# A change to a kernel

A Trainium2 kernel in Tile. Each change is traced through the code before it is run; then its result is given, and at the end why.

## The inputs

From the reference program:

~~~python
D_MODEL = 1024
BATCH = 1
SEQ = 512
DEPTH = 1
CHUNK = 64
MAX_STREAM_CHUNKS = 64
POOL_WINDOWS = (2, 4, 8, 16)
POOL_GROUPS = len(POOL_WINDOWS)
D_POOL = D_MODEL // 2
POOL_GW = D_POOL // POOL_GROUPS
D_CONV = D_MODEL // 2
CONV_WIDTH = 31
N_HEADS = 8
QK_NOPE = 64
QK_ROPE = 32
V_HEAD = 64
Q_LORA = 384
KV_LORA = 256
ROPE_THETA = 10000.0
Q_BLOCK = 128
N_BRANCH = 3
OFF_CONV = D_POOL
OFF_Q = OFF_CONV + 2 * D_CONV
OFF_KV = OFF_Q + Q_LORA
OFF_KR = OFF_KV + KV_LORA
OFF_GATE = OFF_KR + QK_ROPE
D_IN = OFF_GATE + N_BRANCH * D_MODEL
IN_SPLITS = (OFF_CONV, OFF_Q, OFF_KV, OFF_KR, OFF_GATE)
N_EXPERTS = 16
N_GROUPS = 4
EXPERTS_PER_GROUP = N_EXPERTS // N_GROUPS
TOPK_GROUPS = 1
TOP_K = 2
D_EXPERT = 512
MOE_BLOCK = 128
D_PLE = 256
DEEPNORM_ALPHA = (2 * DEPTH) ** 0.25
DEEPNORM_BETA = (8 * DEPTH) ** -0.25
LN_EPS = 1e-5
RMS_EPS = 1e-6
kernel_name = 'hybrid_pool_conv_mla_moe_deepnorm'
~~~

The reference program's inputs, by name, type and shape:

~~~text
x: float32 [1, 512, 1024]
p: float32 [1, 1, 512, 256]
positions: int32 [1, 512]
ln_in_g: float32 [1024]
ln_in_b: float32 [1024]
w_in: float32 [1, 1024, 5280]
b_gate: float32 [1, 3, 1024]
pool_w: float32 [1, 4, 128, 128]
pool_scale: float32 [1, 512]
pool_proj: float32 [1, 512, 1024]
conv_dw: float32 [1, 31, 512]
conv_b: float32 [1, 512]
conv_ln_g: float32 [1, 512]
conv_ln_b: float32 [1, 512]
conv_proj: float32 [1, 512, 1024]
q_norm_g: float32 [1, 384]
w_uq: float32 [1, 384, 768]
kv_norm_g: float32 [1, 256]
w_ukv: float32 [1, 256, 1024]
mla_proj: float32 [1, 512, 1024]
w_out: float32 [1, 1024, 1024]
ln1_g: float32 [1, 1024]
ln1_b: float32 [1, 1024]
w_router: float32 [1024, 16]
router_bias: float32 [16]
exp_w_up: float32 [1, 16, 1024, 1024]
exp_w_down: float32 [1, 16, 512, 1024]
ple_proj: float32 [1, 256, 1024]
ple_gate: float32 [1, 1024, 1024]
ln2_g: float32 [1, 1024]
ln2_b: float32 [1, 1024]
~~~

## The kernel

This version passes the check below. Parts that the changes do not touch are left out, as marked.

~~~python
import itertools
import math
from collections import deque
from contextlib import ExitStack
import concourse.bass as bass
import concourse.tile as tile
from concourse import mybir
from concourse._compat import with_exitstack
from concourse.masks import make_identity
F32 = mybir.dt.float32
F32R = mybir.dt.float32r
BF = mybir.dt.bfloat16
I32 = mybir.dt.int32
AF = mybir.ActivationFunctionType
OP = mybir.AluOpType
AX = mybir.AxisListType
PSUM = bass.MemoryType.PSUM
DRAM = bass.MemoryType.DRAM
P = 128
T = 512
D = 1024
KD = D // P
NT = T // P
NH = 8
E = 16
F = 512
CW = 31
ALPHA = 2.0 ** 0.25
LN_EPS = 1e-5
RMS_EPS = 1e-6
OFF_CONV = 512
OFF_Q = 1536
OFF_GATE = 2208
D_IN = 5280
PLO = (0, 240, 512)
HALF = 512
NEG = -1e30
NU = 13
NV = 10
NR = 8
NS = 7
# ... lines 42 to 44 left out
LA = 3
TAP_LAG = 3
GB_AT = 11
COUNT_AT = 9
FINAL = ('dp', 'dp', 'dp', 'dd')
def sl(i, n=P):
    return slice(i * n, (i + 1) * n)
@with_exitstack
def trunk_kernel(ctx: ExitStack, tc: tile.TileContext, a, out, dbg=None):
    nc = tc.nc
    dbg = dbg or {}
    def pool(stack, name, side="left", **kw):
        return stack.enter_context(tc.tile_pool(name=name, bufs=1, side=side, reuse_waits="tile", **kw))
    const = pool(ctx, "const")
    small = pool(ctx, "small")
    ring = pool(ctx, "ring")
# ... lines 61 to 63 left out
    pers = pool(ctx, "pers")
    gen = pool(mix, "gen")
    right = pool(mrg, "right", side="right")
    h_d = dram.tile([T, D], F32, name="h_d")
    h1_d = dram.tile([T, D], F32, name="h1_d")
    mg_d = dram.tile([D, T], F32, name="mg_d")
    th_d = dram.tile([D, T], F32, name="th_d")
    acc_d = dram.tile([T + P, D], F32, name="acc_d")
    def unit(name, shape, dt=F32R):
        return gen.tile([P] + list(shape), dt, name=name, tag="u", bufs=NU)
    def punit(name, shape, dt=F32R):
        return pers.tile([P] + list(shape), dt, name=name, tag="v", bufs=NV)
    def runit(name, shape, dt=F32R):
        return right.tile([P] + list(shape), dt, name=name, tag="r", bufs=NR)
    def wide(name, n=T, dt=F32):
        return gen.tile([P, n], dt, name=name, tag="s", bufs=NS)
    def keep2k(name, n=T, dt=F32):
        return gen.tile([P, n], dt, name=name, tag="zc", bufs=6)
    def tiny(name, n, bufs=3, dt=F32):
        return small.tile([P, n], dt, name=name, bufs=bufs)
    def acc(name):
        return psum.tile([P, 512], F32, name=name, tag="acc", bufs=4)
    def trp(name, dt=F32):
        return psum.tile([P, 512], dt, name=name, tag="tr", bufs=2)
    def rows(v, i0, n):
        return bass.AP(tensor=v.tensor, offset=v.offset + i0 * P, ap=[[P, n], [1, P]])
    def bcast(v, off, n):
        return bass.AP(tensor=v.tensor, offset=v.offset + off, ap=[[0, P], [1, n]])
    def tok(v, tt, n, w):
        return bass.AP(tensor=v.tensor, offset=v.offset + tt * P * w, ap=[[w, P], [1, n]])
    def wsrc(v, off, ld, nk, ncol):
        return bass.AP(tensor=v.tensor, offset=v.offset + off, ap=[[ld, P], [P * ld, nk], [1, ncol]])
    last_dve = [None]
    def split(raw, hi, lo, scale=None):
        if scale is None:
            nc.scalar.activation(hi, raw, AF.Copy)
            last_dve[0] = nc.vector.tensor_tensor(out=lo, in0=raw, in1=hi.bitcast(F32), op=OP.subtract)
        else:
            nc.scalar.activation(hi, raw, AF.Copy, scale=scale)
            last_dve[0] = nc.vector.scalar_tensor_tensor(out=lo, in0=raw, scalar=scale, in1=hi.bitcast(F32),
                                           op0=OP.mult, op1=OP.subtract)
    def mm3(o, lhs, rhs, first, last):
        nc.tensor.matmul(o, lhs[0], rhs[0], start=first, stop=False)
        nc.tensor.matmul(o, lhs[0], rhs[1], start=False, stop=False)
        nc.tensor.matmul(o, lhs[1], rhs[0], start=False, stop=last)
    ALL = slice(None)
    def pair(hl, *idx):
        return hl[0][idx], hl[1][idx]
    chunks = []
    ready, hls = {}, {}
    def want(key, name, off, ld, nk, ncol, alloc=None, gains=None):
        chunks.append((key, name, off, ld, nk, ncol, alloc, gains))
# ... lines 116 to 118 left out
    def raw_tile(key, shape):
        return gen.tile([P] + shape, F32, name="raw", tag="raw", bufs=3)
    def next_hl(nk, ncol):
        return [ring.tile([P, nk, ncol], F32R, name=n, tag=n, bufs=3) for n in ("whi", "wlo")]
    def emit_raw(i=None, alloc=None):
        i = len(raws) if i is None else i
        key, name, off, ld, nk, ncol = chunks[i][:6]
        pad = E if key[:2] == ("pg", 0) else 0
        raw = (alloc or raw_tile)(i, [nk, pad + ncol])
        if pad:
            nc.sync.dma_start(raw[:, :, :E], wsrc(a["w_router"], key[2] * 4 * P * E, E, nk, E))
        nc.sync.dma_start(raw[:, :, pad:], wsrc(a[name], off, ld, nk, ncol))
        raws[i] = raw
# ... lines 132 to 153 left out
    def take(key, ahead=2):
        i = next(i for i, c in enumerate(chunks) if c[0] == key)
        while emitted[0] < min(i + 1 + ahead, half_chunks):
            emit_chunk()
        while len(raws) < min(i + 4, half_chunks):
            emit_raw()
        return ready.pop(key)
    def junk(n):
        return gen.tile([P, D], BF, name="jk", tag="fa", bufs=1)[:, :n]
# ... lines 163 to 176 left out
    def norm_apply(x, g, b, stats, step, parts=1):
        for i in range(parts):
            c = sl(i, D // parts)
            nc.vector.scalar_tensor_tensor(out=x[:, c], in0=x[:, c], scalar=stats[step], in1=(g, b)[step][:, c],
                                           op0=(OP.add, OP.mult)[step], op1=(OP.mult, OP.add)[step])
    def load_gb(g, b, alloc, queue=nc.sync):
        r = []
        for n, v in (("lng", g), ("lnb", b)):
            t = alloc(n, [D], F32)
            queue.dma_start(t, bcast(v, 0, D))
            r.append(t)
        return r
    def dump(name, tt, src):
        if name in dbg:
            nc.gpsimd.dma_start(dbg[name][sl(tt), :], src)
    xt = []
    def load_x(tt):
        x = punit("xt", [D], F32)
        nc.sync.dma_start(x, tok(a["x"], tt, D, D))
        xt.append(x)
# ... lines 197 to 206 left out
    ident = const.tile([P, P], F32, name="ident")
    make_identity(nc, ident)
    def spin(n):
        if n:
            o = acc("spin")
            for i in range(n):
                nc.tensor.matmul(o, zb[:, :P], zb, start=True, stop=True)
    W = [int(w) for w in '21,1'.split(',')]
    spin(W[0])
    mhalf = const.tile([P, 8], F32, name="mhalf")
    nc.vector.memset(mhalf, -0.5)
    warm = small.tile([P, 1], F32, name="warm", bufs=1)
# ... lines 219 to 229 left out
    def want_qkv(hf):
        want(("uq", hf, 0), "w_uq", 384 * hf, 768, 2, 384, gains=[("q_norm_g", 0), ("q_norm_g", 1)])
        want(("uq", hf, 1), "w_uq", 384 * hf + 2 * P * 768, 768, 1, 384, gains=[("q_norm_g", 2)])
        if hf == 0:
            want_early("q")
        else:
            want_early1("q")
        want(("ukv", hf), "w_ukv", 512 * hf, D, 2, 512, gains=[("kv_norm_g", 0), ("kv_norm_g", 1)])
    EARLY = ['p2', 'q']
    def want_gate(br, m):
        want(("gl", br, m), "w_in", OFF_GATE + br * D + P * m, D_IN, KD, P)
    EARLY1 = []
    def want_early1(ev):
        for i, e in enumerate(EARLY1):
            if e == ev:
                want_gate(1, i)
    def want_early(ev):
        for i, e in enumerate(EARLY):
            if e == ev:
                want_gate(0, i)
    def want_gates(br, proj):
        n = (len(EARLY), len(EARLY1), 0)[br]
        for m in range(KD):
            if m + n < KD:
                want_gate(br, m + n)
            if proj and m % 2 == 0:
                want(("pj", br, m // 2), proj, P * m, D, 4, 256)
# ... lines 257 to 274 left out
    PLK = (4, 3)
    def want_ple(q):
        n = PLO[q + 1] - PLO[q]
        nk = PLK[q]
        for j in range((KD + nk - 1) // nk):
            want(("pg", q, j), "ple_gate", PLO[q] + nk * j * P * D, D, min(nk, KD - nk * j), n)
        want(("pp", q), "ple_proj", PLO[q], D, 2, n)
    def want_expert(part, e):
        nk = KD if part == "xu" else 4
        for k in range(nk):
            want((part, e, k), {"xu": "exp_w_up", "xd": "exp_w_down"}[part], (e * nk + k) * P * D, D, 1, D)
    def want_down(e):
        want_expert("xd", e)
# ... lines 288 to 296 left out
    def late_tile(nk, ncol):
        return [pers.tile([P, nk, ncol], F32R, name=n, tag="v", bufs=NV) for n in ("lhi", "llo")]
    want(("lp",), "ple_proj", HALF, D, 2, HALF, alloc=late_tile)
    for q in range(4):
        want(("lg", q), "ple_gate", HALF + 2 * q * P * D, D, 2, HALF, alloc=late_tile)
    N_LAST = 6
    for ch in 'w23':
# ... lines 304 to 307 left out
    def new_T(name, alloc):
        return [[alloc(f"{name}{s}{q}", [2, T]) for q in range(KD // 2)] for s in range(2)]
    def kT_of(hl, k, cols):
        return hl[0][k // 2][:, k % 2, cols], hl[1][k // 2][:, k % 2, cols]
    def transpose_split(src, tt, hl, banks):
        for q in range(4):
            pp = banks[q]("tp")
            for k in range(2):
                nc.tensor.transpose(pp[:, sl(k)], src[:, sl(2 * q + k)], ident)
            split(pp[:, :256].rearrange("p (k c) -> p k c", k=2), hl[0][q][:, :, sl(tt)], hl[1][q][:, :, sl(tt)])
    def w_in_tile(o, w, cols=ALL):
        for k in range(KD):
            mm3(o[:, cols], pair(w, ALL, k, ALL), kT_of(hT, k, cols), k == 0, k == KD - 1)
    first = {}
    def spare(name):
        return psum.tile([P, 512], F32, name=name, tag="sc", bufs=2)
    PM = 1
# ... lines 325 to 338 left out
    FC = [int(c) for c in '113']
# ... lines 340 to 343 left out
        tt = int(w[1])
# ... lines 345 to 361 left out
    vr = gen.tile([64, P], F32, name="vr", tag="s", bufs=NS)
# ... lines 363 to 370 left out
    dwr = gen.tile([32, 512], F32, name="dwr", tag="s", bufs=NS)
    nc.sync.dma_start(dwr[:CW, :], bass.AP(tensor=a["conv_dw"].tensor, offset=a["conv_dw"].offset,
                                              ap=[[512, CW], [1, 512]]))
    pos_i = gen.tile([P, NT], I32, name="pos_i", bufs=1)
    nc.sync.dma_start(pos_i, bass.AP(tensor=a["positions"].tensor, offset=a["positions"].offset,
                                       ap=[[1, P], [P, NT]]))
    vec = gen.tile([P, nvec], F32, name="vec", bufs=1)
# ... lines 378 to 380 left out
    vhalf = gen.tile([P, nvec], F32, name="vhalf", bufs=1)
    nc.vector.tensor_scalar(vhalf, vec, 0.5, None, op0=OP.mult)
    dw = gen.tile([P, 4, 32], F32, name="dw", bufs=1)
# ... lines 384 to 388 left out
    def vcol(name, i, half=False):
        c = vo[name] + i
        return (vhalf if half else vec)[:, c:c + 1]
    def conv_tile(key):
        if key in first:
            return first[key][0]
        ps = acc("c1")
        w_in_tile(ps, take(key))
        return ps
# ... lines 398 to 411 left out
    TN = [[int(c) for c in w] for w in '3642 2400 35967845 54468546 11 01201300'.split()]
    tap_it = taps()
    plan = []
    CN = 2
    def tap(n):
        plan.append((last_dve[0], n))
        if len(plan) > 3:
            do_tap()
    def do_tap():
        d, n = plan.pop(0)
        with tc.issue_after(d.ins):
            for _ in range(n):
                next(tap_it, None)
# ... lines 425 to 434 left out
        for tt in range(NT):
# ... lines 436 to 457 left out
    def zero_acc(zr):
        nc.gpsimd.memset(zr, 0.0)
        nc.gpsimd.dma_start(acc_d[sl(NT), :].rearrange("p (n c) -> p n c", n=2),
                            zr[:, None, :].to_broadcast([P, 2, 512]))
    zero_acc(wide("zr"))
    posf = gen.tile([P, NT], F32, name="posf", bufs=1)
    nc.vector.tensor_copy(posf, pos_i)
    invf = gen.tile([P, 16], F32, name="invf", bufs=1)
    for j in range(16):
        nc.gpsimd.memset(invf[:, j:j + 1], float(10000.0 ** (-j / 16.0)))
    angles = wide("angles").rearrange("p (s t i) -> p s t i", s=8, t=NT)
    ang = angles[:, 0]
    for tt in range(NT):
# ... lines 471 to 488 left out
    cos2 = gen.tile([P, NT, 2, 16], F32, name="cos2", bufs=1)
    sin2 = gen.tile([P, NT, 2, 16], F32, name="sin2", bufs=1)
# ... lines 491 to 494 left out
    def rope(o, x, tt, n):
        c = cos2[:, tt:tt + 1]
        s = sin2[:, tt:tt + 1]
        if n > 1:
            c = c.to_broadcast([P, n, 2, 16])
            s = s.to_broadcast([P, n, 2, 16])
        ta = gen.tile([P, n, 2, 16], F32, name="ropea", tag=f"ropea{n}", bufs=2)
        tb = gen.tile([P, n, 2, 16], F32, name="ropeb", tag=f"ropeb{n}", bufs=2)
        nc.vector.tensor_tensor(out=ta, in0=x, in1=c, op=OP.mult)
        nc.vector.tensor_tensor(out=tb, in0=x, in1=s, op=OP.mult)
        nc.vector.tensor_tensor(out=o[:, :, 0, :], in0=ta[:, :, 0, :], in1=tb[:, :, 1, :], op=OP.add)
        nc.vector.tensor_tensor(out=o[:, :, 1, :], in0=ta[:, :, 1, :], in1=tb[:, :, 0, :], op=OP.add)
    rcnt = gen.tile([P, 16], F32, name="rcnt", bufs=1)
# ... lines 508 to 513 left out
    krot = gen.tile([P, NT, 1, 2, 16], F32, name="krot", bufs=1)
# ... lines 515 to 535 left out
    def latents_T(tt, latq, latk):
        for k in range(5):
            pp = trp("tl")
            src = latq[:, sl(k)] if k < 3 else latk[:, sl(k - 3)]
            nc.tensor.transpose(pp[:, :P], src, ident)
            split(pp[:, :P], cT[k][:, 0, sl(tt)], cT[k][:, 1, sl(tt)])
    lat = latents(0)
    for tt in range(NT):
# ... lines 544 to 547 left out
    def gate(br, m):
        ps = acc("gl")
        w_in_tile(ps, take(("gl", br, m)))
        th = wide("th")
        nc.scalar.activation(th, ps, AF.Tanh, scale=0.5, bias=vcol("b_gate", br * KD + m, True))
        return th
    ths = {}
    def gate1(m):
        nc.gpsimd.dma_start(th_d[sl(m), :], gate(1, m))
    def early1(ev):
        for j, e in enumerate(EARLY1):
            if e == ev:
                gate1(j)
    def early(ev):
        for j, e in enumerate(EARLY):
            if e == ev:
                ths[j] = gate(0, j)
# ... lines 565 to 586 left out
    def pool_map(g):
        ps = acc("pg")
        mm3(ps, pair(pw, ALL, g, ALL), (mh[0][g // 2][:, g % 2, :], mh[1][g // 2][:, g % 2, :]), True, True)
        split(ps, pm[0][g // 2][:, g % 2, :], pm[1][g // 2][:, g % 2, :], vcol("pool_scale", g))
    QA = 1
    KVS = [int(c) for c in '']
    KR = 0
    PG = 2
# ... lines 595 to 602 left out
    def k_rope():
        pp = trp("tkr")
        for tt in range(NT):
            nc.tensor.transpose(pp[:32, sl(tt)], krot[:, tt].rearrange("p n s i -> p (n s i)"), ident)
        for j in range(2):
            split(pp[:32, None, :].to_broadcast([32, 2, T]), kT[j][0][64:96], kT[j][1][64:96])
# ... lines 609 to 612 left out
        def to_T(src, dst, tt):
            for j in range(2):
                pp = trp("tqk")
                for h in range(2):
                    nc.tensor.transpose(pp[:96, sl(h)], src[:, 2 * j + h, :], ident)
                split(pp[:96, :256].rearrange("p (h c) -> p h c", h=2), dst[j][0][:96, :, sl(tt)],
                      dst[j][1][:96, :, sl(tt)])
# ... lines 620 to 634 left out
        def k_heads(j):
            pk = acc("uk")
            for k in range(2):
                mm3(pk, pair(wkv, ALL, k, sl(j)), (cT[3 + k][:, 0, :], cT[3 + k][:, 1, :]), k == 0, k == 1)
            for h in range(2):
                split(pk[64 * h:64 * h + 64, :], kT[j][0][:64, h, :], kT[j][1][:64, h, :])
        def v_heads(tt):
            pv = acc("uv")[:, :256]
            for k in range(2):
                mm3(pv, (cT[3 + k][:, 0, sl(tt)], cT[3 + k][:, 1, sl(tt)]), pair(wkv, ALL, k, sl(1, 256)), k == 0, k == 1)
            for j in range(2):
                split(pv[:, sl(j)].rearrange("p (h c) -> p h c", h=2), v[j][:, tt, :, 0, :], v[j][:, tt, :, 1, :])
        for tt in range(NT):
# ... lines 648 to 662 left out
    def attend(t, h, qp):
# ... lines 664 to 668 left out
        if j == 0 and qp == 0:
            fas[h // 2] = gen.tile([P, T], F32, name="fa", tag="fa", bufs=1)
        fa = fas[h // 2]
        nk = 2 * qp + 2
        ph = [[gen.tile([P, 2, 256], F32R, name=f"pT{s}", tag="pt", bufs=5) for s in range(2)] for _ in range(qp + 1)]
        for s in range(2):
            nc.gpsimd.memset(ph[qp][s][:, 1, 0:P].bitcast(F32), 0.0)
        for qb in (2 * qp, 2 * qp + 1):
            n = P * (qb + 1)
            nn = max(n, 256)
            ps = psum.tile([P, 512], F32, name="sc", tag="sc", bufs=2)
# ... lines 680 to 697 left out
        po = psum.tile([P, 512], F32, name="po", tag="sc", bufs=2)
# ... lines 699 to 712 left out
    def project(br, m, src, th, part):
        if m % 2 == 0:
            wp[br] = take(("pj", br, m // 2))
        py = acc("y")
        for k in range(4):
            mm3(py, pair(wp[br], ALL, k, sl(m % 2)), (src(0, k), src(1, k)), k == 0, k == 3)
        nc.vector.scalar_tensor_tensor(out=th, in0=th, scalar=1.0, in1=py, op0=OP.add, op1=OP.mult)
        if part:
            pt_ = wide("part")
            nc.gpsimd.dma_start(pt_, mg_d[sl(m), :])
            nc.vector.tensor_tensor(out=th, in0=th, in1=pt_, op=OP.add)
# ... lines 724 to 774 left out
    def lunit(name, shape, dt=F32R):
        return moe.tile([P] + list(shape), dt, name=name, bufs=1)
    def wide(name, n=T, dt=F32):
        return moe.tile([P, n], dt, name=name, tag="s", bufs=4)
    def junk(n):
        return moe.tile([P, D], BF, name="jk", tag="s", bufs=4)[:, :n]
    def rt(n, *s, dt=F32):
        return moe.tile([P] + list(s), dt, name=n, bufs=1)
    raw_slots = deque([[pers, "v", NV, -1] for _ in range(NV)] + [[moe, "mr2", NR2, -1] for _ in range(NR2)])
    hl_slots = deque([(ring, ("whi", "wlo"), 3)] * 3 + [(moe, ("xhi", "xlo"), NP2)] * NP2)
    held = {"gb": True, "pg": True}
    late_raws = {next(i for i, c in enumerate(chunks) if c[0] == ("xu", 0, q)): t
                 for q, t in enumerate(("xe0", "xe1", "ae", "yb"))}
    def raw_free():
        i = raw_slots[0][3]
        return not held[i] if i in held else i < emitted[0]
    def raw_tile(owner, shape, dt=F32):
        slot = raw_slots[0]
        raw_slots.rotate(-1)
        slot[3] = owner
        return slot[0].tile([P] + shape, dt, name="raw", tag=slot[1], bufs=slot[2])
    def next_hl(nk, ncol):
        pl, tags, n = hl_slots[0]
        hl_slots.rotate(-1)
        return [pl.tile([P, nk, ncol], F32R, name=t, tag=t, bufs=n) for t in tags]
    def prefetch():
        while raw_free():
            i = next((i for i in range(emitted[0], len(chunks)) if i not in raws and i not in late_raws), None)
            if i is None:
                return
            if i == len(chunks) - N_LAST:
                for slot in [s_ for s_ in raw_slots if s_[1] == "v"]:
                    raw_slots.remove(slot)
                if not raw_free():
                    return
            emit_raw(i)
    def take(key, ahead=0):
        i = next(i for i, c in enumerate(chunks) if c[0] == key)
        advance(min(i + 1 + ahead, len(chunks)) - emitted[0])
        return ready.pop(key)
    def advance(n):
        for _ in range(n):
            emit_chunk()
            prefetch()
    def gather(si, xg):
        nc.gpsimd.indirect_dma_start(out=xg, out_offset=None, in_=h1_d[:, :],
                                     in_offset=bass.IndirectOffsetOnAxis(ap=si, axis=0),
                                     bounds_check=T - 1, oob_is_err=False)
        return xg
    first = emitted[0]
    while len(raws) < first + GB_AT:
        emit_raw()
    h1 = []
    for tt in range(NT):
        h1.append(resid.tile([P, D], F32, name=f"h1{tt}", bufs=1))
        nc.gpsimd.dma_start(h1[tt], h_d[sl(tt), :])
    gb1 = load_gb(a["ln1_g"], a["ln1_b"], lambda n, s_, dt: raw_tile("gb", s_))
    pg_hl = [raw_tile("pg", [4, PLO[1] + E], F32R) for _ in range(2)]
    pt = [wide(f"pt{j}").rearrange("p (t c) -> p t c", t=2) for j in range(2)]
    for j in range(2):
        nc.sync.dma_start(pt[j], bass.AP(tensor=a["p"].tensor, offset=a["p"].offset + j * 2 * P * 256,
                                         ap=[[256, P], [P * 256, 2], [1, 256]]))
    rbias = rt("rbias", E)
    nc.sync.dma_start(rbias, bcast(a["router_bias"], 0, E))
    prefetch()
    h1T = [lunit(f"h1T{s_}", [KD, T]) for s_ in range(2)]
    pT = [lunit(f"pT{s_}", [2, T]) for s_ in range(2)]
    desc = rt("desc", E)
    nc.gpsimd.iota(desc, pattern=[[-1, E]], base=E, channel_multiplier=0, allow_small_or_imprecise_dtypes=True)
    tri = rt("tri", P, dt=BF)
    nc.gpsimd.memset(tri, 1.0)
    nc.gpsimd.affine_select(out=tri, in_=tri, compare_op=OP.is_gt, fill=0.0, base=0, pattern=[[1, P]],
                            channel_multiplier=-1)
    ones = rt("ones", P, dt=BF)
    nc.gpsimd.memset(ones, 1.0)
    tokid = rt("tokid", NT)
    nc.gpsimd.iota(tokid, pattern=[[P, NT]], base=-T, channel_multiplier=1, allow_small_or_imprecise_dtypes=True)
    slotf = rt("slotf", P)
    nc.gpsimd.iota(slotf, pattern=[[1, P]], base=0, channel_multiplier=0, allow_small_or_imprecise_dtypes=True)
    trash = rt("trash", 1)
    nc.gpsimd.iota(trash, pattern=[[0, 1]], base=0, channel_multiplier=1, allow_small_or_imprecise_dtypes=True)
    ps = {}
    def w_out_tiles(n, q, tt, w):
        for k in range(2):
            mm3(ps[n, tt], kT_of(mT, 2 * q + k, sl(tt)), pair(w, ALL, k, ALL), q == 0 and k == 0, q == 3 and k == 1)
    s1 = rt("s1h", NT, 2)
    def w_out_done(n, tt):
        hr = h1[tt][:, sl(n, 512)]
        nc.vector.scalar_tensor_tensor(out=hr, in0=hr, scalar=ALPHA, in1=ps[n, tt], op0=OP.mult, op1=OP.add,
                                       accum_out=s1[:, tt, n:n + 1])
    for tt in range(NT):
        ps[0, tt] = acc("wo")
    for q in range(4):
        w = take(("wo", 0, q), LA)
        for tt in range(NT):
            w_out_tiles(0, q, tt, w)
        if q == 1:
            for k in range(2):
                pp = trp("pp")
                for tt in range(NT):
                    nc.tensor.transpose(pp[:, sl(tt)], pt[tt // 2][:, tt % 2, sl(k)], ident)
                nc.scalar.activation(pT[0][:, k, :], pp, AF.Copy, scale=0.5)
                nc.vector.scalar_tensor_tensor(out=pT[1][:, k, :], in0=pp, scalar=0.5, in1=pT[0][:, k, :].bitcast(F32),
                                               op0=OP.mult, op1=OP.subtract)
    for tt in range(NT):
        w_out_done(0, tt)
    w2 = [take(("wo", 1, q), 4 - q) for q in range(4)]
    aff = rt("aff", NT, E)
    def norm_sums(tt):
        w_out_done(1, tt)
        nm = tiny("nm", 1)
        nc.vector.tensor_scalar(nm, s1[:, tt, 0:1], s1[:, tt, 1:2], -1.0 / D, op0=OP.add, op1=OP.mult)
        return nm
    def norm_scale(tt, nm):
        s2 = tiny("s2", 1)
        nc.scalar.activation(junk(D), h1[tt], AF.Square, bias=nm, accum_out=s2)
        nc.vector.scalar_tensor_tensor(out=h1[tt], in0=h1[tt], scalar=nm, in1=gb1[0], op0=OP.add, op1=OP.mult)
        ve = tiny("ve", 1)
        nc.vector.tensor_scalar(ve, s2, 1.0 / D, LN_EPS, op0=OP.mult, op1=OP.add)
        rs = tiny("rs", 1)
        nc.gpsimd.tensor_tensor(out=rs, in0=ve, in1=mhalf[:, :1], op=OP.pow)
        return rs
    def norm_shift(tt, rs):
        nc.vector.scalar_tensor_tensor(out=h1[tt], in0=h1[tt], scalar=rs, in1=gb1[1], op0=OP.mult, op1=OP.add)
        nc.gpsimd.dma_start(h1_d[sl(tt), :], h1[tt])
        dump("h1", tt, h1[tt])
    def h1_T(tt, bank=trp):
        for q in range(2):
            pp = bank("tp")
            for k in range(4):
                nc.tensor.transpose(pp[:, sl(k)], h1[tt][:, sl(4 * q + k)], ident)
            split(pp.rearrange("p (k c) -> p k c", k=4), h1T[0][:, sl(q, 4), sl(tt)], h1T[1][:, sl(q, 4), sl(tt)])
    pw_ = {}
    pgs = {}
    def ple_gate(q, tt, k0=0, k1=KD):
        n = PLO[q + 1] - PLO[q] + (E if q == 0 else 0)
        if k0 == 0:
            pgs[q, tt] = acc("plg")[:, :n]
        for k in range(k0, k1):
            j, i = divmod(k, PLK[q])
            if ("pg", q, j) not in pw_:
                pw_["pg", q, j] = take(("pg", q, j))
            mm3(pgs[q, tt], (h1T[0][:, k, sl(tt)], h1T[1][:, k, sl(tt)]), pair(pw_["pg", q, j], ALL, i, ALL),
                k == 0, k == KD - 1)
    def ple_act(q, tt, th):
        pg = pgs[q, tt]
        if q == 0:
            nc.scalar.activation(aff[:, tt, :], pg[:, :E], AF.Tanh, scale=0.5)
            pg = pg[:, E:]
        nc.scalar.activation(th, pg, AF.Tanh, scale=0.5)
    def ple_proj(q, tt, pe):
        if ("pp", q) not in pw_:
            pw_["pp", q] = take(("pp", q))
        for k in range(2):
            mm3(pe, (pT[0][:, k, sl(tt)], pT[1][:, k, sl(tt)]), pair(pw_["pp", q], ALL, k, ALL), k == 0, k == 1)
    def ple_mm(q, tt, k0=0):
        ple_gate(q, tt, k0)
        n = PLO[q + 1] - PLO[q]
        th = moe.tile([P, n], F32, name="eth", bufs=3)
        ple_act(q, tt, th)
        pe = acc("pe") if q == 1 and tt < 2 else psum.tile([P, 512], F32, name="pe", tag="sc", bufs=2)
        ple_proj(q, tt, pe[:, :n])
        return q, tt, th, pe[:, :n]
    def ple_mul(th, pe):
        nc.vector.scalar_tensor_tensor(out=th, in0=th, scalar=1.0, in1=pe, op0=OP.add, op1=OP.mult)
    def ple_sum(q, tt, th):
        hr = h1[tt][:, PLO[q]:PLO[q + 1]]
        nc.vector.scalar_tensor_tensor(out=hr, in0=hr, scalar=ALPHA, in1=th, op0=OP.mult, op1=OP.add)
    def ple_add(q, tt, th, pe):
        ple_mul(th, pe)
        ple_sum(q, tt, th)
    def w_out_row(tt, qs):
        for q in qs:
            if q == 0:
                ps[1, tt] = psum.tile([P, 512], F32, name="wo", tag="sc", bufs=2)
            w_out_tiles(1, q, tt, w2[q])
    w_out_row(0, range(4))
    norm_shift(0, norm_scale(0, norm_sums(0)))
    w_out_row(1, range(4))
    sums = norm_sums(1)
    w_out_row(2, range(1))
    h1_T(0)
    norm_shift(1, norm_scale(1, sums))
    w_out_row(2, range(1, 4))
    w_out_row(3, range(1))
    sums = norm_sums(2)
    advance(1)
    h1_T(1)
    rs = norm_scale(2, sums)
    w_out_row(3, range(1, 4))
    sums = norm_sums(3)
    norm_shift(2, rs)
    rs = norm_scale(3, sums)
    mrg.close()
    moer = pool(ctx, "moer", side="right")
    raw_slots.extendleft([[moer, "mr3", NR3, -1] for _ in range(NR3)])
    for i, t in late_raws.items():
        emit_raw(i, lambda i, shape: moer.tile([P] + shape, F32, name="raw", tag=t, bufs=1))
    advance(1)
    norm_shift(3, rs)
    held["gb"] = False
    prefetch()
    th0 = [wide("th0").rearrange("p (t c) -> p t c", t=2)[:, :, :PLO[1]] for _ in range(2)]
    ple_gate(0, 0)
    ple_act(0, 0, th0[0][:, 0])
    h1_T(2, acc)
    ple_gate(0, 1, 0, 4)
    h1_T(3)
    ple_gate(0, 1, 4)
    ple_act(0, 1, th0[0][:, 1])
    advance(2)
    ple_gate(0, 2)
    ple_act(0, 2, th0[1][:, 0])
    ple_gate(0, 3)
    ple_act(0, 3, th0[1][:, 1])
    held["pg"] = False
    nc.vector.tensor_scalar(aff, aff, 1.0, 0.5, op0=OP.add, op1=OP.mult)
    sel = rt("sel", NT, E)
    nc.vector.tensor_tensor(out=sel, in0=aff, in1=rbias[:, None, :].to_broadcast([P, NT, E]), op=OP.add)
    s4 = sel.rearrange("p t (g e) -> p (t g) e", e=4)
    pr6 = rt("pr6", NT * 4, 6)
    nc.vector.tensor_tensor(out=pr6[:, :, 0:3], in0=s4[:, :, 0:3], in1=s4[:, :, 1:4], op=OP.add)
    nc.vector.tensor_tensor(out=pr6[:, :, 3:5], in0=s4[:, :, 0:2], in1=s4[:, :, 2:4], op=OP.add)
    nc.vector.tensor_tensor(out=pr6[:, :, 5:6], in0=s4[:, :, 0:1], in1=s4[:, :, 3:4], op=OP.add)
    gs = rt("gs", NT, 4)
    nc.vector.tensor_reduce(out=gs.rearrange("p t g -> p (t g)"), in_=pr6, axis=AX.X, op=OP.max)
    def first_max(v, n, name, o=None):
        mx = rt(name + "m", NT)
        nc.vector.tensor_reduce(out=mx, in_=v, axis=AX.X, op=OP.max)
        if o is None:
            o = rt(name, NT, n)
        nc.vector.tensor_tensor(out=o, in0=v, in1=mx[:, :, None].to_broadcast([P, NT, n]), op=OP.is_equal)
        nc.vector.tensor_tensor(out=o, in0=o, in1=desc[:, None, :n].to_broadcast([P, NT, n]), op=OP.mult)
        nc.vector.tensor_reduce(out=mx, in_=o, axis=AX.X, op=OP.max)
        nc.vector.tensor_tensor(out=o, in0=desc[:, None, :n].to_broadcast([P, NT, n]),
                                in1=mx[:, :, None].to_broadcast([P, NT, n]), op=OP.is_equal)
        return o
    kept = first_max(gs, 4, "keep")
    advance(1)
    pe0 = []
    for j in range(2):
        pe = psum.tile([P, 512], F32, name="pe0", tag="sc", bufs=2)
        pe0.append(pe.rearrange("p (t c) -> p t c", t=2)[:, :, :PLO[1]])
        for t2 in range(2):
            ple_proj(0, 2 * j + t2, pe0[j][:, t2])
    selm = rt("selm", NT, E)
    sm4 = selm.rearrange("p t (g e) -> p (t g) e", e=4)
    def per_expert(v):
        return v.rearrange("p t g -> p (t g)")[:, :, None].to_broadcast([P, NT * 4, 4])
    nc.vector.tensor_tensor(out=sm4, in0=s4, in1=per_expert(kept), op=OP.mult)
    off = rt("off", NT, 4)
    nc.vector.tensor_scalar(off, kept, 1.0, 1e30, op0=OP.subtract, op1=OP.mult)
    nc.vector.tensor_tensor(out=sm4, in0=sm4, in1=per_expert(off), op=OP.add)
    rv = [rt(f"rv{c}", NT, 3, E) for c in range(2)]
    oh = [rv[c][:, :, 2, :] for c in range(2)]
    first_max(selm, E, "oh0", oh[0])
    selm2 = rt("selm2", NT, E)
    nc.vector.scalar_tensor_tensor(out=selm2, in0=oh[0], scalar=-2e30, in1=selm, op0=OP.mult, op1=OP.add)
    first_max(selm2, E, "oh1", oh[1])
    ohb = rt("ohb", NT, E, dt=BF)
    nc.vector.tensor_tensor(out=ohb, in0=oh[0], in1=oh[1], op=OP.add)
    f0 = ple_mm(1, 0)
    ple_gate(1, 1)
    pps = trp("pos")
    for tt in range(NT):
        o = pps[:, sl(tt, E)]
        for t2 in range(tt + 1):
            nc.tensor.matmul(o, tri if t2 == tt else ones, ohb[:, t2, :], start=t2 == 0, stop=t2 == tt)
    wts = rt("wts", NT, 2)
    wsum = rt("wsum", NT)
    pk_ = rt("pk", NT, 2)
    prod = [rt(f"prod{c}", NT, E) for c in range(2)]
    for c in range(2):
        nc.vector.tensor_tensor(out=prod[c], in0=aff, in1=oh[c], op=OP.mult)
    for c in range(2):
        nc.vector.tensor_reduce(out=wts[:, :, c], in_=prod[c], axis=AX.X, op=OP.add)
    nc.vector.tensor_reduce(out=wsum, in_=wts, axis=AX.X, op=OP.add)
    for c in range(2):
        nc.vector.tensor_tensor(out=rv[c][:, :, 0, :], in0=oh[c], in1=tokid[:, :, None].to_broadcast([P, NT, E]),
                                op=OP.mult)
    nc.vector.reciprocal(wsum, wsum)
    pos = pps[:, :NT * E].rearrange("p (t e) -> p t e", t=NT)
    for c in range(2):
        nc.vector.tensor_tensor(out=prod[c], in0=pos, in1=oh[c], op=OP.mult)
    nc.vector.tensor_tensor(out=wts, in0=wts, in1=wsum[:, :, None].to_broadcast([P, NT, 2]), op=OP.mult)
    for c in range(2):
        nc.vector.tensor_reduce(out=pk_[:, :, c], in_=prod[c], axis=AX.X, op=OP.add)
    avs = []
    for c in range(2):
        nc.vector.tensor_tensor(out=rv[c][:, :, 1, :], in0=oh[c], in1=wts[:, :, c:c + 1].to_broadcast([P, NT, E]),
                                op=OP.mult)
        av = wide("av").rearrange("p (t s) -> p t s", t=NT)
        nc.vector.tensor_tensor(out=av, in0=slotf[:, None, :].to_broadcast([P, NT, P]),
                                in1=pk_[:, :, c:c + 1].to_broadcast([P, NT, P]), op=OP.is_equal)
        avs.append(av)
    for j in range(2):
        ple_mul(th0[j], pe0[j])
    f1 = ple_mm(1, 1, KD)
    ple_gate(1, 2, 0, 4)
    pslot = trp("slot")
    for c in range(2):
        for tt in range(NT):
            nc.tensor.matmul(pslot[:, :48], avs[c][:, tt, :], rv[c][:, tt].rearrange("p a e -> p (a e)"),
                             start=(c == 0 and tt == 0), stop=(c == 1 and tt == NT - 1))
    gidx = rt("gidx", E, dt=I32)
    nc.vector.tensor_scalar(gidx, pslot[:, :E], float(T), None, op0=OP.add)
    xg = moer.tile([P, D], F32, name="xg", tag="xg", bufs=1)
    nc.gpsimd.memset(xg, 0.0)
    gather(gidx[:, 0:1], xg)
    ple_add(*f0)
    f2 = ple_mm(1, 2, 4)
    ple_add(*f1)
    advance(1)
    for tt in range(NT):
        ple_sum(0, tt, th0[tt // 2][:, tt % 2])
    sv = rt("sv", 3, E)
    nc.vector.tensor_copy(sv.rearrange("p a e -> p (a e)"), pslot[:, :48])
    sif = rt("sif", E)
    nc.vector.tensor_scalar(sif, sv[:, 2, :], -1.0, 1.0, op0=OP.mult, op1=OP.add)
    nc.vector.scalar_tensor_tensor(out=sif, in0=sif, scalar=trash, in1=sv[:, 0, :], op0=OP.mult, op1=OP.add)
    sidx = rt("sidx", E, dt=I32)
    nc.vector.tensor_scalar(sidx, sif, float(T), None, op0=OP.add)
    ple_add(*f2)
    ple_gate(1, 3, 0, 4)
    advance(1)
    def gathered():
        return [moer.tile([P, KD, P], F32R, name=f"xe{s_}", tag=f"xe{s_}", bufs=1) for s_ in range(2)]
    def flip(xg, q, xe):
        pp = trp("tx")
        for k in range(4):
            nc.tensor.transpose(pp[:, sl(k)], xg[:, sl(4 * q + k)], ident)
        split(pp.rearrange("p (k c) -> p k c", k=4), xe[0][:, sl(q, 4), :], xe[1][:, sl(q, 4), :])
    def up_proj(xe, w_up, up, count):
        for _ in range(count):
            k, n, w = next(w_up)
            mm3(up[n], pair(xe, ALL, k, ALL), w, k == 0, k == KD - 1)
    def glu(up):
        s = wide("s")
        nc.scalar.activation(s, up[0], AF.Silu)
        nc.vector.tensor_tensor(out=s, in0=s, in1=up[1], op=OP.mult)
        return s
    def act_T(s, tag="ae"):
        pp = trp("ta")
        for k in range(4):
            nc.tensor.transpose(pp[:, sl(k)], s[:, sl(k)], ident)
        ae = moer.tile([P, 2, 4, P], F32R, name="ae", tag=tag, bufs=1)
        ae = [ae[:, s_] for s_ in range(2)]
        split(pp.rearrange("p (k c) -> p k c", k=4), ae[0], ae[1])
        return ae
    def down_proj(ae, w_dn):
        dn = [psum.tile([P, 512], F32, name="dn", tag="sc", bufs=2) for _ in range(2)]
        for k, n, w in w_dn:
            mm3(dn[n], pair(ae, ALL, k, ALL), w, k == 0, k == 3)
        return dn
    def scatter(dn, wt, si, tag="yb"):
        yb = moer.tile([P, D], F32, name="yb", tag=tag, bufs=1)
        for n in range(2):
            nc.scalar.activation(yb[:, sl(n, 512)], dn[n], AF.Copy, scale=wt)
        nc.gpsimd.indirect_dma_start(out=acc_d[:, :], out_offset=bass.IndirectOffsetOnAxis(ap=si, axis=0),
                                     in_=yb, in_offset=None, compute_op=OP.add)
    def stream(key, first, last, ahead=None):
        for k in range(first, last):
            w = take(key + (k,), ahead)
            for n in range(2):
                yield k, n, pair(w, ALL, 0, sl(n, 512))
    def row_stream(v, base, nk):
        for k in range(nk):
            raw = raw_tile(None, [2, 512])
            ix = small.tile([P, 1], I32, name="ix", bufs=4)
            nc.vector.tensor_scalar(ix, base, float(k * P), None, op0=OP.add)
            nc.gpsimd.indirect_dma_start(out=raw.rearrange("p n c -> p (n c)"), out_offset=None,
                                         in_=v.rearrange("l e k n -> (l e k) n"),
                                         in_offset=bass.IndirectOffsetOnAxis(ap=ix, axis=0))
            hl = next_hl(2, 512)
            split(raw, hl[0], hl[1])
            for n in range(2):
                yield k, n, pair(hl, ALL, n, ALL)
    def extra_block(i, cum, cume, eid, lane):
        def st(n, *s, dt=F32):
            return moe.tile([P] + list(s), dt, name=n, tag="x" + n, bufs=1)
        es = st("es", E)
        nc.vector.tensor_scalar(es, cum, float(i), None, op0=OP.is_le)
        le = st("le", E)
        nc.vector.tensor_scalar(le, cume, float(i), None, op0=OP.is_gt)
        nc.vector.tensor_tensor(out=es, in0=es, in1=le, op=OP.mult)
        eb = st("eb", 2, E)
        nc.vector.tensor_tensor(out=eb[:, 0, :], in0=es, in1=eid, op=OP.mult)
        nc.vector.tensor_scalar(eb[:, 1, :], cum, -1.0, float(i + 1), op0=OP.mult, op1=OP.add)
        nc.vector.tensor_tensor(out=eb[:, 1, :], in0=eb[:, 1, :], in1=es, op=OP.mult)
        er = st("er", 2)
        nc.vector.tensor_reduce(out=er, in_=eb, axis=AX.X, op=OP.add)
        shift = st("shift", 1)
        nc.vector.tensor_scalar(shift, er[:, 1:2], float(P), None, op0=OP.mult)
        pslot = trp("slot")
        for c in range(2):
            for tt in range(NT):
                hit = st("hit", E)
                nc.vector.tensor_tensor(out=hit, in0=oh[c][:, tt, :], in1=es, op=OP.mult)
                rv = st("rvx", 3)
                nc.vector.tensor_reduce(out=rv[:, 2:3], in_=hit, axis=AX.X, op=OP.add)
                nc.vector.tensor_tensor(out=rv[:, 0:1], in0=rv[:, 2:3], in1=tokid[:, tt:tt + 1], op=OP.mult)
                nc.vector.tensor_tensor(out=rv[:, 1:2], in0=rv[:, 2:3], in1=wts[:, tt, c:c + 1], op=OP.mult)
                sp = st("sp", 1)
                nc.vector.tensor_tensor(out=sp, in0=pk_[:, tt, c:c + 1], in1=shift, op=OP.subtract)
                av = wide("av")[:, :P]
                nc.vector.tensor_scalar(av, slotf, sp, None, op0=OP.is_equal)
                nc.tensor.matmul(pslot[:, :3], av, rv, start=(c == 0 and tt == 0), stop=(c == 1 and tt == NT - 1))
        sx = st("sx", 3)
        nc.vector.tensor_copy(sx, pslot[:, :3])
        sf = st("sf", 1)
        nc.vector.tensor_scalar(sf, sx[:, 2:3], -1.0, 1.0, op0=OP.mult, op1=OP.add)
        nc.vector.scalar_tensor_tensor(out=sf, in0=sf, scalar=trash, in1=sx[:, 0:1], op0=OP.mult, op1=OP.add)
        si = st("si", 1, dt=I32)
        nc.vector.tensor_scalar(si, sf, float(T), None, op0=OP.add)
        bu = st("bu", 1)
        nc.vector.tensor_scalar(bu, er[:, 0:1], float(D), lane, op0=OP.mult, op1=OP.add)
        bd = st("bd", 1)
        nc.vector.tensor_scalar(bd, er[:, 0:1], float(F), lane, op0=OP.mult, op1=OP.add)
        up = down_tiles()
        xg = raw_tile(None, [D])
        nc.gpsimd.memset(xg, 0.0)
        gather(si, xg)
        xe = gathered()
        for q in range(2):
            flip(xg, q, xe)
        up_proj(xe, row_stream(a["exp_w_up"], bu, KD), up, 2 * KD)
        scatter(down_proj(act_T(glu(up)), row_stream(a["exp_w_down"], bd, 4)), sx[:, 1:2], si, "xe0")
    def overflow(n_extra):
        with tc.If(n_extra > 0, label="extra"):
            eid = rt("eid", E)
            nc.gpsimd.iota(eid, pattern=[[1, E]], base=0, channel_multiplier=0, allow_small_or_imprecise_dtypes=True)
            lane = rt("lane", 1)
            nc.gpsimd.iota(lane, pattern=[[0, 1]], base=0, channel_multiplier=1, allow_small_or_imprecise_dtypes=True)
            cume = rt("cume", E)
            nc.vector.tensor_copy(cume[:, 0:1], over[:, 0:1])
            for j in range(1, E):
                nc.vector.tensor_tensor(out=cume[:, j:j + 1], in0=cume[:, j - 1:j], in1=over[:, j:j + 1], op=OP.add)
            cum = rt("cum", E)
            nc.vector.tensor_tensor(out=cum, in0=cume, in1=over, op=OP.subtract)
            for i in range(7):
                extra_block(i, cum, cume, eid, lane)
    def final_loads():
        for tt in range(NT):
            nc.sync.dma_start(h1[tt], acc_d[sl(tt), :])
    def up_part(e, half):
        if half == 0:
            ups[e] = [acc("up") for _ in range(2)]
        for q in range(2):
            k = 4 * half + 2 * q
            up_proj(xe, stream(("xu", e), k, k + 2, LA if e < E - 1 else 2), ups[e], 4)
            if half == 1 and e == 0:
                flip(xg, q, xe)
    def down_tiles(last=False):
        if last:
            return [acc("dn") for _ in range(2)]
        return [psum.tile([P, 512], F32, name="dn", tag="sc", bufs=2) for _ in range(2)]
    def down_part(dn, ae, e, k0, ahead):
        for k, n, w in stream(("xd", e), k0, k0 + 1, ahead):
            mm3(dn[n], pair(ae, ALL, k, ALL), w, k == 0, k == 3)
    def down(ae, e, tag="yb"):
        dn = down_tiles(e == E - 1)
        for k in range(4):
            down_part(dn, ae, e, k, LA)
        scatter(dn, sv[:, 1, e:e + 1], sidx[:, e:e + 1], tag)
    gb2 = []
    def last_downs(ae, s):
        dn = down_tiles()
        for k in range(4):
            down_part(dn, ae, E - 2, k, LA)
            if k == 1:
                ae2 = act_T(s, "xg")
        scatter(dn, sv[:, 1, E - 2:E - 1], sidx[:, E - 2:E - 1])
        assert len(raws) == len(chunks)
        down(ae2, E - 1, "xe0")
        advance(len(chunks) - emitted[0])
        tags = iter(("yb", "xg"))
        gb2.extend(load_gb(a["ln2_g"], a["ln2_b"],
                           lambda n, s_, dt: moer.tile([P] + s_, dt, name="lng2", tag=next(tags), bufs=1)))
    ups = {}
    xe = gathered()
    for q in range(2):
        flip(xg, q, xe)
    gather(gidx[:, 1:2], xg)
    ple_add(*ple_mm(1, 3, 4))
    up_part(0, 0)
    pcn = trp("cnt")
    for tt in range(NT):
        nc.tensor.matmul(pcn[:, :E], ones, ohb[:, tt, :], start=tt == 0, stop=tt == NT - 1)
    over = rt("over", E)
    nc.vector.tensor_scalar(over, pcn[:, :E], 128.0, None, op0=OP.is_gt)
    for j in (2, 3):
        nc.vector.scalar_tensor_tensor(out=over, in0=pcn[:, :E], scalar=128.0 * j, in1=over, op0=OP.is_gt, op1=OP.add)
    nov = rt("nov", 2)
    nc.vector.tensor_reduce(out=nov[:, 0:1], in_=over, axis=AX.X, op=OP.add)
    nc.vector.tensor_scalar(nov[:, 1:2], nov[:, 0:1], 1.0, None, op0=OP.min)
    novi = rt("novi", 2, dt=I32)
    nc.vector.tensor_copy(novi, nov)
    up_part(0, 1)
    for e in range(E):
        s = glu(ups[e])
        if 0 < e < E - 1:
            for q in range(2):
                flip(xg, q, xe)
        if e + 2 < E:
            gather(gidx[:, e + 2:e + 3], xg)
        if e == 0:
            for tt in range(NT):
                nc.gpsimd.tensor_scalar(h1[tt][:, HALF:], h1[tt][:, HALF:], ALPHA, None, op0=OP.mult)
                nc.gpsimd.dma_start(acc_d[sl(tt), :], h1[tt])
        if 0 < e < E - 1:
            down(ae, e - 1)
        elif e == E - 1:
            last_downs(ae, s)
        if 0 < e < E - 1:
            ae = act_T(s)
        if e + 1 < E:
            up_part(e + 1, 0)
            if e == 0:
                ae = act_T(s)
            up_part(e + 1, 1)
        if e == COUNT_AT:
            n_extra = nc.values_load(novi[0:1, 0:1], min_val=0, max_val=7)
            any_extra = nc.values_load(novi[0:1, 1:2], min_val=0, max_val=1)
            tc.mark_branch_hint_location("extra", any_extra, engines=mybir.ALL_ENGINES)
    manual.close()
    overflow(n_extra)
    manual.enter_context(tc.manual_schedule())
    final_loads()
    lg = [ready.pop(("lg", q)) for q in range(4)]
    lp = ready.pop(("lp",))
    eps = rt("eps", 1)
    nc.vector.memset(eps, LN_EPS)
    def columns(tt):
        n = 2 if tt == NT - 1 else 1
        return [slice(i * HALF // n, (i + 1) * HALF // n) for i in range(n)]
    def late_embedding(tt):
        pe, pg = acc("pe"), acc("plg")
        for k in range(2):
            mm3(pe, (pT[0][:, k, sl(tt)], pT[1][:, k, sl(tt)]), pair(lp, ALL, k, ALL), k == 0, k == 1)
        for c in columns(tt):
            for k in range(KD):
                mm3(pg[:, c], (h1T[0][:, k, sl(tt)], h1T[1][:, k, sl(tt)]), pair(lg[k // 2], ALL, k % 2, c),
                    k == 0, k == KD - 1)
        return pe, pg
    def gated(tt, pe, pg):
        th = wide("th")
        for c in columns(tt):
            nc.scalar.activation(th[:, c], pg[:, c], AF.Tanh, scale=0.5)
        if tt < NT - 1:
            ple_mul(th, pe)
        else:
            nc.scalar.activation(tiny("rs", 1), eps, AF.Sqrt)
        return th
    def final_norm(tt, th, pe):
        x = [h1[tt][:, sl(n, HALF)] for n in range(2)]
        cs_ = columns(tt)
        bst = tiny("bst", 24).rearrange("p (n c) -> p n c", c=6)[:, :2 * len(cs_)]
        if tt == NT - 1:
            for i, c in enumerate(cs_):
                nc.vector.bn_stats(out=bst[:, i, :], in_=x[0][:, c])
        for i, c in enumerate(cs_):
            if tt == NT - 1:
                ple_mul(th[:, c], pe[:, c])
            else:
                nc.vector.bn_stats(out=bst[:, i, :], in_=x[0][:, c])
            nc.vector.tensor_tensor(out=x[1][:, c], in0=x[1][:, c], in1=th[:, c], op=OP.add)
            nc.vector.bn_stats(out=bst[:, len(cs_) + i, :], in_=x[1][:, c])
        ag = tiny("ag", 2)
        nc.vector.bn_aggr(out=ag, in_=bst.rearrange("p n c -> p (n c)"))
        ve = tiny("ve", 1)
        rs = tiny("rs", 1)
        def scaled(n):
            nc.vector.scalar_tensor_tensor(out=x[n], in0=x[n], scalar=ag[:, 0:1], in1=gb2[0][:, sl(n, HALF)],
                                           op0=OP.subtract, op1=OP.mult)
        if tt < NT - 1:
            nc.vector.tensor_scalar(ve, ag[:, 1:2], LN_EPS, None, op0=OP.add)
            nc.gpsimd.tensor_tensor(out=rs, in0=ve, in1=mhalf[:, :1], op=OP.pow)
            scaled(1)
        else:
            nc.scalar.activation(rs, ag[:, 1:2], AF.Sqrt, bias=eps)
            nc.vector.tensor_scalar(ve, ag[:, 1:2], LN_EPS, -0.5, op0=OP.add, op1=OP.mult)
            scaled(1)
            nc.vector.reciprocal(rs, rs)
            nc.vector.scalar_tensor_tensor(out=ve, in0=rs, scalar=rs, in1=ve, op0=OP.mult, op1=OP.mult)
            r0, rs = rs, tiny("rs", 1)
            nc.vector.scalar_tensor_tensor(out=rs, in0=ve, scalar=1.5, in1=r0, op0=OP.add, op1=OP.mult)
        scaled(0)
        for n in (1, 0):
            if FINAL[tt][n] == "p":
                nc.scalar.activation(x[n], x[n], AF.Copy, scale=rs)
                nc.gpsimd.tensor_tensor(out=x[n], in0=x[n], in1=gb2[1][:, sl(n, HALF)], op=OP.add)
            else:
                nc.vector.scalar_tensor_tensor(out=x[n], in0=x[n], scalar=rs, in1=gb2[1][:, sl(n, HALF)],
                                               op0=OP.mult, op1=OP.add)
            nc.sync.dma_start(out[sl(tt), sl(n, HALF)], x[n])
    ths = {}
    for tt in range(NT):
        pe, pg = late_embedding(tt)
        ths[tt] = gated(tt, pe, pg)
        for t_ in {0: (), 1: (0, 1)}.get(tt, (tt,)):
            final_norm(t_, ths[t_], pe)
    manual.close()
_INS = ['x', 'p', 'positions', 'ln_in_g', 'ln_in_b', 'w_in', 'b_gate', 'pool_w', 'pool_scale', 'pool_proj',
        'conv_dw', 'conv_b', 'conv_ln_g', 'conv_ln_b', 'conv_proj', 'q_norm_g', 'w_uq', 'kv_norm_g', 'w_ukv',
        'mla_proj', 'w_out', 'ln1_g', 'ln1_b', 'w_router', 'router_bias', 'exp_w_up', 'exp_w_down', 'ple_proj',
        'ple_gate', 'ln2_g', 'ln2_b']
def kernel(**inputs):
    import numpy as np
    import concourse.bacc as bacc
    from concourse.bass_utils import run_bass_kernel_spmd
    nc = bacc.Bacc("TRN2", target_bir_lowering=False, num_devices=1)
    arrays, aps = {}, {}
    for name in _INS:
        v = np.ascontiguousarray(inputs[name])
        arrays[f"in_{name}_dram"] = v
        aps[name] = nc.dram_tensor(f"in_{name}_dram", v.shape, mybir.dt.from_np(v.dtype), kind="ExternalInput").ap()
    out = nc.dram_tensor("out_0_dram", (1, T, D), F32, kind="ExternalOutput").ap()
    with tile.TileContext(nc) as tc:
        trunk_kernel(tc, aps, out.rearrange("b t d -> (b t) d"))
    r = run_bass_kernel_spmd(nc, [arrays], core_ids=[0])
    return r.results[0]["out_0_dram"]
~~~

## The check

Each version is built for the chip and then run in the instruction-level simulator with its race detector on. The run must end, and the outputs must be finite and agree with the reference within bounds. A version can fail by a data race, a semaphore race, a deadlock, NaN or inf, wrong values, a read of memory that it has not written, or a refusal by the build. The simulator fills memory that was never written with NaN and refuses most reads of bytes that still belong to an earlier tile. Tile gives a tile its slot at its first write; tiles of one tag take their slots in the order in which the code first writes them, while other ready work may be reordered; a deadlock over slots is found when the kernel is built.

## Change 1, to the kernel above

~~~diff
--- before.py
+++ after.py
@@ -982,7 +982,7 @@
     h1_T(3)
     ple_gate(0, 1, 4)
     ple_act(0, 1, th0[0][:, 1])
-    advance(2)
+    advance(3)
     ple_gate(0, 2)
     ple_act(0, 2, th0[1][:, 0])
     ple_gate(0, 3)
@@ -1033,13 +1033,16 @@
     first_max(selm2, E, "oh1", oh[1])
     ohb = rt("ohb", NT, E, dt=BF)
     nc.vector.tensor_tensor(out=ohb, in0=oh[0], in1=oh[1], op=OP.add)
-    f0 = ple_mm(1, 0)
+    ple_gate(1, 0)
     ple_gate(1, 1)
     pps = trp("pos")
     for tt in range(NT):
         o = pps[:, sl(tt, E)]
         for t2 in range(tt + 1):
             nc.tensor.matmul(o, tri if t2 == tt else ones, ohb[:, t2, :], start=t2 == 0, stop=t2 == tt)
+    f0 = ple_mm(1, 0, KD)
+    ple_gate(1, 2, 0, 4)
+    f1 = ple_mm(1, 1, KD)
     wts = rt("wts", NT, 2)
     wsum = rt("wsum", NT)
     pk_ = rt("pk", NT, 2)
@@ -1067,10 +1070,6 @@
         nc.vector.tensor_tensor(out=av, in0=slotf[:, None, :].to_broadcast([P, NT, P]),
                                 in1=pk_[:, :, c:c + 1].to_broadcast([P, NT, P]), op=OP.is_equal)
         avs.append(av)
-    for j in range(2):
-        ple_mul(th0[j], pe0[j])
-    f1 = ple_mm(1, 1, KD)
-    ple_gate(1, 2, 0, 4)
     pslot = trp("slot")
     for c in range(2):
         for tt in range(NT):
@@ -1078,25 +1077,20 @@
                              start=(c == 0 and tt == 0), stop=(c == 1 and tt == NT - 1))
     gidx = rt("gidx", E, dt=I32)
     nc.vector.tensor_scalar(gidx, pslot[:, :E], float(T), None, op0=OP.add)
+    sv = rt("sv", 3, E)
+    nc.vector.tensor_copy(sv.rearrange("p a e -> p (a e)"), pslot[:, :48])
     xg = moer.tile([P, D], F32, name="xg", tag="xg", bufs=1)
     nc.gpsimd.memset(xg, 0.0)
     gather(gidx[:, 0:1], xg)
+    for j in range(2):
+        ple_mul(th0[j], pe0[j])
     ple_add(*f0)
     f2 = ple_mm(1, 2, 4)
     ple_add(*f1)
-    advance(1)
-    for tt in range(NT):
-        ple_sum(0, tt, th0[tt // 2][:, tt % 2])
-    sv = rt("sv", 3, E)
-    nc.vector.tensor_copy(sv.rearrange("p a e -> p (a e)"), pslot[:, :48])
-    sif = rt("sif", E)
-    nc.vector.tensor_scalar(sif, sv[:, 2, :], -1.0, 1.0, op0=OP.mult, op1=OP.add)
-    nc.vector.scalar_tensor_tensor(out=sif, in0=sif, scalar=trash, in1=sv[:, 0, :], op0=OP.mult, op1=OP.add)
-    sidx = rt("sidx", E, dt=I32)
-    nc.vector.tensor_scalar(sidx, sif, float(T), None, op0=OP.add)
-    ple_add(*f2)
     ple_gate(1, 3, 0, 4)
     advance(1)
+    f3 = ple_mm(1, 3, 4)
+    ple_add(*f2)
     def gathered():
         return [moer.tile([P, KD, P], F32R, name=f"xe{s_}", tag=f"xe{s_}", bufs=1) for s_ in range(2)]
     def flip(xg, q, xe):
@@ -1255,7 +1249,15 @@
     for q in range(2):
         flip(xg, q, xe)
     gather(gidx[:, 1:2], xg)
-    ple_add(*ple_mm(1, 3, 4))
+    advance(1)
+    ple_add(*f3)
+    for tt in range(NT):
+        ple_sum(0, tt, th0[tt // 2][:, tt % 2])
+    sif = rt("sif", E)
+    nc.vector.tensor_scalar(sif, sv[:, 2, :], -1.0, 1.0, op0=OP.mult, op1=OP.add)
+    nc.vector.scalar_tensor_tensor(out=sif, in0=sif, scalar=trash, in1=sv[:, 0, :], op0=OP.mult, op1=OP.add)
+    sidx = rt("sidx", E, dt=I32)
+    nc.vector.tensor_scalar(sidx, sif, float(T), None, op0=OP.add)
     up_part(0, 0)
     pcn = trp("cnt")
     for tt in range(NT):
~~~

### Trace

1. Hunks in order.
 - `advance(2)` becomes `advance(3)`: one more weight chunk split before `ple_gate(0, 2)`.
 - `f0 = ple_mm(1, 0)` becomes `ple_gate(1, 0)`, and `f0`, a half gate (1,2) and `f1` follow the "pos" matmuls: tags acc, eth, and the "pp" chunk.
 - The `ple_mul(th0[j], pe0[j])` pair moves behind the first gather: tags sc and s.
 - `sv` moves up. One `advance(1)`, the `ple_sum` loop and `sif`/`sidx` leave. `f3` is computed before `gathered` is defined.
 - After the flips and the second gather: `advance(1)`, `ple_add(*f3)`, the sums, `sif`, `sidx`.

2. Does the acc tag (4 banks) still turn? First writes run: plg(1,0), plg(1,1), pe of f0, plg(1,2), pe of f1, plg(1,3). Pe of f1 takes the bank of plg(1,0), whose reader is `ple_act` inside f0, issued earlier. Plg(1,3) takes that of plg(1,1), read inside f1. The two "up" banks then follow pe of f0, freed by `ple_add(*f0)`, and plg(1,2), freed by the act in f2. No bank waits on later code.

3. Tag sc (2 banks): pe0[0] and pe0[1] fill both. f2 needs pe0[0] and f3 needs pe0[1]; both `ple_mul` calls stand ahead of f2. The next user, `down_tiles` at e=1, comes after `ple_add(*f2)` and `ple_add(*f3)`.

4. Tag eth has 3 slots and four users. f3's `th` takes f0's, and `ple_add(*f0)` is earlier. Tag s (4): `th0` twice and `av` twice; the next `wide("s")` is in `glu(ups[0])`, after the moved `ple_sum` loop. Both close.

5. Names: `sv` is written before `sif` reads it; `sidx` is first read in `down` at e=1; `f3` is unpacked after its definition. The moved sums finish writing `h1` ahead of the e=0 `dma_start(acc_d[sl(tt), :], h1[tt])`, so that store sees them. `k0=KD` gives an empty gate loop, so f0 and f1 add no matmul to a finished group.

6. Weight chunks emitted, counted from `w2`. `take(("wo",1,0),4)` ends one past ("wo",1,3): pg(0,0). Two `advance(1)` give pg(0,1) and pp(0). `want_ple` makes two pg chunks for q=0 (8 over 4), three for q=1 (8 over 3), and pp after each. `emit_chunk` and the lines ordering these wants are left out; the following uses the order that `want_ple` and the takes imply.
 - Old: `advance(2)` pg(1,0), pg(1,1); `advance(1)` pg(1,2); `take(("pp",1))` inside f0 emits pp(1); two `advance(1)` emit ("xu",0,0) and ("xu",0,1). All of that preceded `xe = gathered()`.
 - New: `advance(3)` pg(1,0..2); `advance(1)` pp(1); f0's take adds nothing; `advance(1)` emits ("xu",0,0). Then the flips come, and only afterwards the added `advance(1)` emits ("xu",0,1).

7. Does something need ("xu",0,1) split before the flips? `late_raws` pairs ("xu",0,q) with tags "xe0", "xe1", "ae", "yb", and the raws are made by `moer.tile(..., tag=t, bufs=1)`. So the raw of ("xu",0,1) sits in the only slot of tag "xe1". `gathered()` makes `xe` with `tag=f"xe{s_}", bufs=1`: xe[1] wants that very slot.

8. Following it: `flip(xg, 0, xe)` calls `split(..., xe[0]..., xe[1]...)`. xe[0] replaces the raw of ("xu",0,0), already split: free. The DVE subtract writing xe[1] needs the raw of ("xu",0,1) released, and its reader is the split of that chunk, in the `advance(1)` after both flips. That split ends in a DVE subtract too, behind the flip's subtract. The Trainium skill says the VectorE queue is strict FIFO, so the flip waits for an instruction behind itself.

9. Could reordering rescue it? `manual.close()` ahead of `overflow` and the later `manual.enter_context(tc.manual_schedule())` show this stretch is under a manual schedule, so code order holds. Could a different want order have emitted ("xu",0,1) earlier? The old version had seven ple chunks plus two advances, reaching exactly ("xu",0,1), and the new one has one emission fewer before the flips. A spare emission would need an unseen arrangement.

10. Remaining: hl slots. The earlier pg(1,2) is emitted while pg(0,*) and pp(0) still live; NP2 is left out, though `pg_hl` is evidently one chunk's hi/lo pair. Not decided, and also a slot wait if it fails.

11. Weighing: steps 2–5 close. Step 8 is a slot cycle on tag "xe1", independent of timing, which slot assignment should meet while building, before any value is computed. The forecast is a deadlock.

Verdict before the run: it deadlocks (chance of passing: 5 in 100).

### Result

The version deadlocked.

~~~text
DeadlockException: Deadlock detected!
Tile raw_5223 (needed by I-5224, InstDMACopy from kernel.py::130) is waiting for a slot of tag 'v' of pool 'pers' (bufs=10); all of that tag's slots are held by raw_4378, raw_4408, raw_4452, raw_4482, raw_4516, raw_4520, raw_4652, raw_4913, raw_4915, raw_4917.
Tile xe1_5170 (needed by I-5177, InstTensorTensor from kernel.py::100) is waiting for a slot of tag 'xe1' (without tag= or offset=, a tile's tag is its name) of pool 'moer' (bufs=1); all of that tag's slots are held by raw_4713.
Tile whi_5219 (needed by I-5221, InstActivation from kernel.py::99) is waiting for a slot of tag 'whi' (without tag= or offset=, a tile's tag is its name) of pool 'ring' (bufs=3); all of that tag's slots are held by whi_5142, whi_5205, whi_5209.
If the tiles on a line above must be live at the same time, raise bufs= for their tag or give some of them another tag.
  line 1394, in kernel: with tile.TileContext(nc) as tc:
~~~

## Trying a fix

Step 8 found it: `xe1_5170`, needed by the flip's subtract I-5177, waits for the single `xe1` slot held by `raw_4713`, whose split follows in the added `advance(1)`. That emission must precede both flips; the `v` and `whi` waits likely only follow from this stall.

~~~diff
--- before.py
+++ after.py
@@ -1246,9 +1246,9 @@
                            lambda n, s_, dt: moer.tile([P] + s_, dt, name="lng2", tag=next(tags), bufs=1)))
     ups = {}
+    advance(1)
     xe = gathered()
     for q in range(2):
         flip(xg, q, xe)
     gather(gidx[:, 1:2], xg)
-    advance(1)
     ple_add(*f3)
     for tt in range(NT):
~~~

The raw in `xe1` is now read by its split before the flip writes `xe[1]`, so the slot comes free without later code. The emission count before the flips equals the old version's. `f3` has already issued the last reads of the pg and pp chunks, so ring slots are less pressed than before. The six-chunk stretch after `advance(3)` lies ahead of the reported stall and evidently passed. A left-out emission detail or a race remains possible, but success is likely. Chance of passing: 90 in 100.

The patched version passed the check.

The run confirms the cure for the check; no run was made on a chip. Six emissions again precede the flips, and that emission is the only line moved. Given up is the split of `("xu", 0, 1)` behind the second gather; any place between the emission of `("xu", 0, 0)` and the first flip should serve as well. That the `v` and `whi` waits only followed was a guess, and it fits the pass.

## Why change 1 failed

A tile waits at its first write until its tag has a free slot, and a release cannot supply it when the releasing instruction stands behind that write on the same engine's queue. Here the write of `xe[1]` and the last read of the raw are both VectorE subtracts, and the manual schedule of step 9 keeps them in code order. Code behind the write on another engine may still go ahead. Before the change, two `advance(1)` calls and the take of `("pp", 1)` stood between the gate chunks and `gathered()`, so both late raws had been split when `xe` was first written.

On a chip. The build stops while the instructions are being ordered, so no program exists and nothing reaches a chip.

The trace in hindsight. The forecast of the trace was right. Steps 6 to 8 decided it, and they hold. The recount agrees: 3 + 1 + 1 = 5 emissions before the flips, against 2 + 1 + 1 + 1 + 1 = 6 with the take of `("pp", 1)`.

Step 6 rested on the left-out order of the wants, and step 8 on the left-out `emit_chunk` for the statement that the split ends in a DVE subtract; `raw_4713` holding the slot and the pass after one moved emission bear out the order. Step 10 guessed at `pg_hl`; its doubt about slots at `advance(3)` is settled, since the patched version keeps that line and passes.

To carry over. When an edit moves or removes a prefetch step such as `advance(1)`, count the emissions before the first write of every tile that shares a one-slot tag with a raw still to be split.
